# A change to a kernel

A Trainium2 kernel in raw Bass. Each change is traced through the code before it is run; then its result is given, and at the end why.

## The inputs

From the reference program:

~~~python
D_MODEL = 1024
BATCH = 1
SEQ = 1024
DEPTH = 2
DEC_BATCH = 8
DEC_SEQ = 8
PAST_LEN = 512
PAGE_SIZE = 128
N_MIXERS = 2
N_GDN = (DEPTH + 1) // 2
N_NSA = DEPTH // 2
GDN_HEADS = 8
GDN_DK = 128
GDN_DV = 128
GDN_CONV = 4
GDN_CHUNK = 64
GDN_QKV = GDN_HEADS * (2 * GDN_DK + GDN_DV)
GDN_IN = GDN_QKV + GDN_HEADS * GDN_DV + 2 * GDN_HEADS
NSA_HEADS = 16
NSA_KV_GROUPS = 2
NSA_HPG = NSA_HEADS // NSA_KV_GROUPS
NSA_DH = 64
NSA_KV_DIM = NSA_KV_GROUPS * NSA_DH
CMP_LEN = 32
CMP_STRIDE = 16
CMP_HID = 256
SEL_BLOCK = 64
SEL_TOP = 16
WINDOW = 512
Q_BLOCK = 128
NSA_IN = NSA_HEADS * NSA_DH + 6 * NSA_KV_DIM + 3 * NSA_HEADS
D_FF = ((-(-8 * D_MODEL // 3) + 255) // 256) * 256
RMS_EPS = 1e-6
L2_EPS = 1e-6
NEG_BIG = -1e30
kernel_name = 'hybrid_gdn_nsa_decoder_step'
~~~

The reference program's inputs, by name, type and shape:

~~~text
x_prompt: float32 [1, 1024, 1024]
x_sample: float32 [8, 8, 1024]
cache_nsa_kv: float32 [1, 40, 128, 4, 2, 64]
cache_nsa_win: float32 [1, 8, 512, 2, 2, 64]
state_gdn: float32 [1, 8, 8, 128, 128]
state_gdn_conv: float32 [1, 8, 3, 3072]
page_table: int32 [8, 4]
norm1_w: float32 [2, 1024]
norm2_w: float32 [2, 1024]
final_norm_w: float32 [1024]
gdn_w_in: float32 [1, 1024, 4112]
gdn_conv_w: float32 [1, 4, 3072]
gdn_A_log: float32 [1, 8]
gdn_dt_bias: float32 [1, 8]
gdn_norm_w: float32 [1, 128]
gdn_w_out: float32 [1, 1024, 1024]
nsa_w_in: float32 [1, 1024, 1840]
nsa_pe_k: float32 [1, 32, 64]
nsa_pe_v: float32 [1, 32, 64]
nsa_cmp_w1_k: float32 [1, 2048, 256]
nsa_cmp_w2_k: float32 [1, 256, 64]
nsa_cmp_w1_v: float32 [1, 2048, 256]
nsa_cmp_w2_v: float32 [1, 256, 64]
nsa_w_out: float32 [1, 1024, 1024]
ffn_w_in: float32 [2, 1024, 5632]
ffn_w_out: float32 [2, 2816, 1024]
~~~

## The kernel

This version passes the check below. Parts that the changes do not touch are left out, as marked.

~~~python
from contextlib import ExitStack
import numpy as np
import concourse.bass as bass
from concourse import mybir
F32 = mybir.dt.float32
I32 = mybir.dt.int32
ALU = mybir.AluOpType
ACT = mybir.ActivationFunctionType
AX = mybir.AxisListType
ds = bass.ds
P = 128
D = 1024
KD = D // P
TP = 1024
NB, TS = 8, 8
NS = NB * TS
NT = TP + NS
HG = 8
NC = TP // P
QKV = 3 * HG * P
PAST = 512
DFF = 2816
KF = DFF // P
NH = 16
DH = 64
NPG = 4
NPHYS = 40
NCMP = 63
NCMPS = 31
# ... lines 30 to 76 left out
def open_core(nc, ctx, io):
    c = Core()
    c.nc, c.io = nc, io
    c.n = 0
    c.open_sems = []
    def sb(name, cols):
        return ctx.enter_context(nc.sbuf_tensor(name, [P, cols], F32))
# ... lines 84 to 87 left out
    c.xnf = c.xn.rearrange("p k t -> p (k t)")
# ... lines 89 to 96 left out
    c.par = c.work[:, o + 1224:o + 1224 + 54 * HG]
    c.ps = ctx.enter_context(nc.psum_tensor("ps", [P, 4096], F32))
    c.pages = ctx.enter_context(nc.sbuf_tensor("pages", [1, NB * NPG], I32))
    c.at = 0
    return c
def const(c, name):
    o, w = CONST[name]
    return c.ct[:, o:o + w]
def take(c, cols):
    a = c.work[:, c.at:c.at + cols]
    c.at += cols
    assert c.at <= c.W, c.at
    return a
def bank(c, b, n=1):
    return c.ps[:, 512 * b:512 * (b + n)]
# ... lines 112 to 122 left out
def sems(nc, ctx, c, *names):
    c.n += 1
    new = [nc.alloc_semaphore(f"{n}_{c.n}") for n in names]
    c.open_sems += new
    return new
# ... lines 128 to 132 left out
def load_stage(c):
    nc, io = c.nc, c.io
    c.at = 0
    rows = take(c, 9 * D).rearrange("p (t d) -> p t d", t=9)
    cv = take(c, QKV)
    vec = take(c, 4 * P)
    with ExitStack() as ctx:
        ld, ldc, tr, ev, zero, cpy = sems(nc, ctx, c, "loaded", "consts_loaded", "turned", "evacuated", "zeroed", "zero2")
# ... lines 141 to 214 left out
def proj_stage(c, nk, tiles, src, rhs, wbuf, evac):
    nc = c.nc
    with ExitStack() as ctx:
        w0, w1, mm0, mm1, free0, free1 = sems(
            nc, ctx, c, "w0_loaded", "w1_loaded", "tile0_done", "tile1_done", "tile0_taken", "tile1_taken")
        wl, mmd, free = (w0, w1), (mm0, mm1), (free0, free1)
# ... lines 221 to 254 left out
def ffn_stages(c, layer):
    nc, io = c.nc, c.io
    c.at = 0
    hid = take(c, KF * NT)
# ... lines 259 to 317 left out
def gate_stage(c):
    nc, io = c.nc, c.io
# ... lines 320 to 326 left out
    par = c.par.rearrange("p (h q c) -> p q c h", h=HG, q=6)
# ... lines 328 to 330 left out
    with ExitStack() as ctx:
        ld, z, pm, step, a1, pg = sems(nc, ctx, c, "gate_inputs", "zeroed", "products", "vector_step", "scalar_step", "sums")
        with nc.Block() as block:
# ... lines 334 to 359 left out
            def _(act):
# ... lines 361 to 365 left out
                act.activation(t2, t2, ACT.Ln, bias=const(c, "one")).then_inc(a1, 1)
                act.wait_ge(step, 11)
                act.activation(par[:, TAIL], v(gs), ACT.Exp).then_inc(a1, 1)
                act.activation(par[:, ETOT], v(tot), ACT.Exp).then_inc(a1, 1)
            @block.vector
            def _(dve):
                dve.wait_ge(z, 3)
                dve.wait_ge(pm, 1)
# ... lines 374 to 386 left out
                dve.tensor_scalar(par[:, NBETA], par[:, BETA], -1.0, None, ALU.mult).then_inc(step, 1)
# ... lines 388 to 400 left out
                dve.tensor_copy(par[:, GCUM], v(gs)).then_inc(step, 1)
# ... lines 402 to 423 left out
def gdn_stage(c):
    nc, io = c.nc, c.io
# ... lines 426 to 445 left out
    def par(q, n, height):
# ... lines 447 to 454 left out
    def ps(base, g, k, height=None, width=None):
# ... lines 456 to 473 left out
    with ExitStack() as ctx:
        names = ["parked", "states_loaded", "states_stored", "state_out"] + [f"w{j}_loaded" for j in range(4)]
        (parked, s0l, sns, sto, *wl) = sems(nc, ctx, c, *names)
        (pj, hist, raw, conv, sil, sqd, ssd, rooted, nconv, kq, vz, lnd) = sems(
            nc, ctx, c, "tile_projected", "history_set", "tile_copied", "conv_done", "activated",
            "squared", "summed", "root_ready", "conv_rows_kept", "key_query_ready", "value_gate_ready", "log_taken")
        (p1, p2, p3, a1, v1, a2, v2, v3, mlr, pr, psr, yr, xr) = sems(
            nc, ctx, c, "turned_products", "query_key", "l_turned", "tail_keys", "differences", "decays", "l_and_scores",
            "x_begun", "l_masked", "p_product", "p_copied", "y_products", "x_updated")
        (ksr, rr, ur, usr, dsr, str_) = sems(nc, ctx, c, "key_state", "rhs_ready", "u_product", "u_copied", "state_product", "state_ready")
        (kss, kstc, kst2, rs, u2, us2, um2, o2, oc2, sn2) = sems(
            nc, ctx, c, "s_key_state", "s_copied", "s_turned", "s_rhs", "s_u", "s_u_copied", "s_u_spread", "s_out", "s_out_copied", "s_states")
        (oc, osq, oss, ort, yd, dc, pc, first_step) = sems(
            nc, ctx, c, "o_copied", "o_squared", "o_summed", "o_rooted", "y_done", "vector_chain", "params_copied", "first_conv_chain")
        with nc.Block() as block:
            @block.sync
            def _(sp):
                for s in (sto, sns):
                    sp.sem_inc(s, 1)
                sp.dma_start(park, c.xTf).then_inc(parked, 16)
                for j in range(4):
                    sp.dma_start(w[j], w_in[:, :, j * D:j * D + P]).then_inc(wl[j], 16)
                sp.dma_start(s0.rearrange("p (b v) -> p b v", b=NB), io["state_gdn"][0][:, 0].rearrange("b k v -> k b v")).then_inc(s0l, 16)
                for j in range(4):
                    sp.wait_ge(pj, j + 1)
                    sp.dma_start(w[j], w_in[:, :, P + j * D:2 * P + j * D]).then_inc(wl[j], 16)
                def head(i, more, weights):
                    if weights:
                        for j in range(4):
                            sp.wait_ge(pj, i * 4 + j + 5)
                            sp.dma_start(w[j], w_in[:, :, ds((i + 2) * P + j * D, P)]).then_inc(wl[j], 16)
                    sp.wait_ge(str_, i * 8 + 8)
                    sp.dma_start(io["out6"][0, 0][ds(i, 1)].rearrange("o k v -> k (o v)"), st[1]).then_inc(sto, 16)
# ... lines 507 to 509 left out
                    if more:
                        sp.dma_start(s0.rearrange("p (b v) -> p b v", b=NB),
                                     io["state_gdn"][0][:, ds(i + 1, 1)].rearrange("b o k v -> k (b o) v")).then_inc(s0l, 16)
# ... lines 513 to 519 left out
            def _(pe):
# ... lines 521 to 523 left out
                def tile_products(n, j, peeled):
                    pe.wait_ge(wl[j], n * 16 + 16)
# ... lines 526 to 540 left out
                def head(i, more):
# ... lines 542 to 566 left out
                            pe.transpose(ps(A, g, k, width=P), blk(kT, g, k, P), const(c, "ident"))
                        for k in range(n):
                            pe.transpose(ps(B, g, k, width=P), blk(vT, g, k, P), const(c, "ident"))
# ... lines 570 to 585 left out
                            mm = pe.transpose(ps(B, g, k), blk(e1, g, k), const(c, "ident")[0:r, 0:r])
# ... lines 587 to 621 left out
                    pe.transpose(c.ps[0:NS, B:B + P], kst, const(c, "ident")).then_inc(kst2, 1)
# ... lines 623 to 674 left out
            def _(act):
                act.wait_ge(parked, 16)
                act.sem_inc(ort, 1)
                def take_tile(n, j, peeled):
                    act.wait_ge(pj, n * 4 + j + 1)
                    (_, w0, acc), (o, w1, acc2) = proj_parts(c, PJ)
                    if j == 3:
                        act.activation(like(nxt[3][:, 0:w0], acc), acc, ACT.Copy).then_inc(raw, 1)
                        act.activation(nxt[3][:, o:o + w1], acc2, ACT.Copy).then_inc(raw, 1)
# ... lines 684 to 689 left out
                    act.activation(sview(cin, 3, TS), acc2[:, TP - o:].rearrange("p (b t) -> p b t", b=NB), ACT.Copy).then_inc(raw, 1)
# ... lines 691 to 694 left out
                def silus(n):
                    act.wait_ge(conv, n * 3 + 2)
                    act.activation(nxt[0], nxt[0], ACT.Silu).then_inc(sil, 1)
                    act.activation(nxt[1], nxt[1], ACT.Silu).then_inc(sil, 1)
# ... lines 699 to 706 left out
                def head(i, more):
                    turn = Turn(lambda j: take_tile(i + 1, j, False), more)
                    act.wait_ge(conv, i * 3 + 3)
                    act.activation(vT, nxt[2], ACT.Silu).then_inc(vz, 1)
                    act.wait_ge(yd, i + 1)
                    act.activation(zT, nxt[3], ACT.Silu).then_inc(vz, 1)
                    for gi, g in enumerate(GROUPS):
# ... lines 714 to 726 left out
                        if gi == 1:
# ... lines 728 to 736 left out
                            act.activation(oS[:, 512:TP], c.ps[:, C:C + 512], ACT.Copy).then_inc(oc, 1)
# ... lines 738 to 753 left out
                    act.activation(oS[:, TP:NT], c.ps[:, Dp:Dp + NS], ACT.Copy).then_inc(oc2, 1)
                    act.activation(osq_[:, TP:NT], c.ps[:, Dp:Dp + NS], ACT.Square).then_inc(osq, 1)
                    act.wait_ge(oss, i + 1)
                    for o, cnt, acc in proj_parts(c, 2):
                        act.activation(like(pp[:, o:o + cnt], acc), acc, ACT.Ln, bias=const(c, "eps"), scale=1.0 / P).then_inc(ort, 1)
# ... lines 759 to 770 left out
            def _(dve):
                dve.wait_ge(parked, 16)
                dve.sem_inc(sn2, 1)
                dve.sem_inc(yd, 1)
                CHAIN = 20
                def conv_tile(n, j, settle):
# ... lines 777 to 782 left out
                    for t in range(1, 4):
                        tap = cw[:, 3 * t + j:3 * t + j + 1]
                        dve.scalar_tensor_tensor(out=y, in0=cin[:, t:t + TP], scalar=tap, in1=y, op0=ALU.mult, op1=ALU.add)
                        ins = dve.scalar_tensor_tensor(out=ys, in0=sview(cin, t, TS), scalar=tap, in1=ys, op0=ALU.mult, op1=ALU.add)
                        if t < 3:
                            settle(ins)
                        else:
                            ins.then_inc(conv, 1)
                def head(i, more):
                    n_chain = [0]
                    def settle(ins):
                        n_chain[0] += 1
                        ins.then_inc(dc, 1)
# ... lines 796 to 802 left out
                    dve.tensor_copy(parh, c.par[:, ds(i * NPAR, NPAR)]).then_inc(pc, 1)
                    for j, dst in ((1, kT), (0, qT)):
                        dve.wait_ge(rooted, i * 2 + j + 1)
                        dve.tensor_tensor(dst, nxt[j], rq[j], ALU.mult).then_inc(kq, 1)
# ... lines 807 to 810 left out
                    for gi, g in enumerate(GROUPS):
# ... lines 812 to 816 left out
                        for k in range(g["n"]):
                            gc = par(GCUM, g["c0"] + k, g["r"])
                            dve.tensor_scalar(blk(e1, g, k), ps(C, g, k), gc, 0.0, ALU.subtract, ALU.max)
                            ins = dve.tensor_scalar(blk(e2, g, k), ps(C, g, k), gc, 0.0, ALU.subtract, ALU.min)
                        ins.then_inc(v1, 1)
# ... lines 822 to 841 left out
                        dve.tensor_tensor(grp(x, g), mask("ident", g), grp(x, g), ALU.subtract)
                        settle(dve.tensor_tensor(grp(xt, g), grp(lt, g), mask("mt1", g), ALU.mult))
                        dve.tensor_tensor(grp(xt, g), mask("ident", g), grp(xt, g), ALU.subtract).then_inc(v3, 1)
# ... lines 845 to 881 left out
                    for b in range(NB):
                        ins = dve.scalar_tensor_tensor(out=sn[:, b * P:(b + 1) * P], in0=s0[:, b * P:(b + 1) * P], scalar=eb[:, b:b + 1],
                                                       in1=c.ps[:, A + P * b:A + P * b + P], op0=ALU.mult, op1=ALU.add)
                    ins.then_inc(sn2, 1)
# ... lines 886 to 893 left out
                def settle_first(ins):
                    n_first[0] += 1
                    ins.then_inc(first_step, 1)
# ... lines 897 to 944 left out
    with ExitStack() as ctx:
        back, tr, ev, st_ = sems(nc, ctx, c, "residual_back", "turned", "evacuated", "conv_stored")
        with nc.Block() as block:
            @block.sync
            def _(sp):
                sp.dma_start(c.xTf, park).then_inc(back, 16)
                sp.wait_ge(ev, 24)
# ... lines 952 to 956 left out
            def _(pe):
                for n in range(24):
                    if n >= 8:
                        pe.wait_ge(ev, n - 7)
                    pe.transpose(bank(c, n % 8)[0:27, 0:P], c.newconv[:, n * 27:(n + 1) * 27], const(c, "ident")).then_inc(tr, 1)
            @block.vector
            def _(dve):
                for n in range(24):
                    dve.wait_ge(tr, n + 1)
                    dve.tensor_copy(conv_rows[0:27, n * P:(n + 1) * P], bank(c, n % 8)[0:27, 0:P]).then_inc(ev, 1)
# ... lines 967 to 969 left out
def final_stage(c):
    nc, io = c.nc, c.io
    norm_stage(c, 4, c.xn, 0)
    c.at = 0
    rows = take(c, 9 * D).rearrange("p (t d) -> p t d", t=9)
    jobs = [(t, k) for t in range(9) for k in range(KD)]
    with ExitStack() as ctx:
        tr, ev, st_ = sems(nc, ctx, c, "turned", "evacuated", "rows_stored")
        with nc.Block() as block:
            @block.tensor
            def _(pe):
                for n, (t, k) in enumerate(jobs):
                    if n >= 8:
                        pe.wait_ge(ev, n - 7)
                    r = P if t < 8 else NS
                    pe.transpose(bank(c, n % 8)[0:r, 0:P], c.xn[:, k, t * P:t * P + r], const(c, "ident")).then_inc(tr, 1)
            @block.vector
            def _(dve):
                for n, (t, k) in enumerate(jobs):
                    dve.wait_ge(tr, n + 1)
                    r = P if t < 8 else NS
                    dve.tensor_copy(rows[0:r, t, k * P:(k + 1) * P], bank(c, n % 8)[0:r, 0:P]).then_inc(ev, 1)
            @block.sync
            def _(sp):
                for t in range(9):
                    sp.wait_ge(ev, 8 * t + 8)
                    if t < 8:
                        sp.dma_start(io["out0"][0, t * P:(t + 1) * P, :], rows[:, t, :]).then_inc(st_, 16)
                    else:
                        sp.dma_start(io["out1"].rearrange("b t d -> (b t) d"), rows[0:NS, t, :]).then_inc(st_, 16)
# ... lines 1000 to 1002 left out
def nsa_buffers(c):
# ... lines 1004 to 1007 left out
    a.kvT = take(c, 6 * NT).rearrange("p (k t) -> p k t", k=6)
    a.rows = take(c, 9 * 6 * P).rearrange("p (t f) -> p t f", t=9)
    a.gates = take(c, 9 * 48).rearrange("p (t f) -> p t f", t=9)
    a.kc = take(c, 320)
    a.vcp = take(c, P)
    a.vcs = take(c, NB * P)
# ... lines 1014 to 1017 left out
def nsa_project(c, a):
    nc, io = c.nc, c.io
# ... lines 1020 to 1023 left out
    def q_src(m, j):
        return [(wb[j][:, :, g * DH:(g + 1) * DH], w_in[:, :, ds(m * DH + g * HG * DH, DH)]) for g in range(2)]
    def q_evac(dve, m, parts):
        for o, n, acc in parts:
            yield dve.tensor_scalar(like(a.qTf[:, ds(m * NT + o, n)], acc), acc, DH ** -0.5, None, ALU.mult)
    proj_stage(c, KD, HG, q_src, c.xn, wb, q_evac)
    kvf = a.kvT.rearrange("p k t -> p (k t)")
    def kv_evac(dve, m, parts):
        for o, n, acc in parts:
            yield dve.tensor_copy(like(kvf[:, ds(m * NT + o, n)], acc), acc)
    proj_stage(c, KD, 6, lambda m, j: [(wb[j], w_in[:, :, ds(m * P + D, P)])], c.xn, wb, kv_evac)
    park = nc.dram_tensor("decode_gates", (NS, 48), F32).ap()
    jobs = [(t, k) for t in range(9) for k in range(6)]
    with ExitStack() as ctx:
        wl, gm, gd, tr, ev, gst, vn, st = sems(nc, ctx, c, "gate_w_loaded", "gates_multiplied", "gates_done", "turned", "evacuated",
                                               "gates_parked", "new_rows_placed", "rows_stored")
        with nc.Block() as block:
            @block.sync
            def _(sp):
                sp.dma_start(wg, w_in[:, :, 1792:1840]).then_inc(wl, 16)
                sp.dma_start(io["out5"][0].rearrange("b r k g d -> b r (k g d)")[:, 0:PAST - TS],
                             io["cache_nsa_win"][0].rearrange("b r k g d -> b r (k g d)")[:, TS:PAST]).then_inc(st, 16)
# ... lines 1046 to 1051 left out
                sp.wait_ge(ev, len(jobs))
                for b in range(NB):
                    for n, k in enumerate((3, 5)):
                        o = (b * 2 + n) * P
                        sp.dma_start(a.vnew[0:TS, o:o + P], a.rows[b * TS:(b + 1) * TS, 8, k * P:(k + 1) * P]).then_inc(vn, 16)
                sp.dma_start(io["out2"][0, 0].rearrange("(t p) k g d -> p t (k g d)", p=P), a.rows[:, 0:8, 0:512]).then_inc(st, 16)
                sp.dma_start(io["out3"][0].rearrange("b t k g d -> (b t) (k g d)"), a.rows[0:NS, 8, 0:512]).then_inc(st, 16)
                sp.dma_start(io["out4"][0, 0].rearrange("(t p) k g d -> p t (k g d)", p=P), a.rows[:, 4:8, 512:768]).then_inc(st, 16)
                for b in range(NB):
                    sp.dma_start(io["out5"][0, b].rearrange("r k g d -> r (k g d)")[PAST - TS:PAST],
                                 a.rows[b * TS:(b + 1) * TS, 8, 512:768]).then_inc(st, 16)
                sp.wait_ge(st, 16 * (4 + NB))
                sp.wait_ge(vn, 16 * (NH + 2 * NB))
            @block.tensor
            def _(pe):
                pe.wait_ge(wl, 16)
                for t in range(9):
                    n = P if t < 8 else NS
                    for k in range(KD):
                        mm = pe.matmul(bank(c, 0)[0:n, 48 * t:48 * t + 48], c.xn[:, k, t * P:t * P + n], wg[:, k, :],
                                       start=(k == 0), stop=(k == KD - 1))
                mm.then_inc(gm, 1)
                for n, (t, k) in enumerate(jobs):
                    if n >= 7:
                        pe.wait_ge(ev, n - 6)
                    r = P if t < 8 else NS
                    pe.transpose(bank(c, 1 + n % 7)[0:r, 0:P], a.kvT[:, k, t * P:t * P + r], const(c, "ident")).then_inc(tr, 1)
            @block.scalar
            def _(act):
                act.wait_ge(gm, 1)
                act.activation(a.gates[:, 0:8, :], bank(c, 0)[:, 0:384].rearrange("p (t f) -> p t f", t=8), ACT.Sigmoid).then_inc(gd, 1)
                act.activation(a.gates[0:NS, 8, :], bank(c, 0)[0:NS, 384:432], ACT.Sigmoid).then_inc(gd, 1)
            @block.vector
            def _(dve):
                for n, (t, k) in enumerate(jobs):
# ... lines 1087 to 1196 stand in the diff
    qs = [a.kvT[:, n, 0:TP] for n in range(2)]
    pr = [take(c, 1024 + 640 + 64) for _ in range(2)]
    pts = [take(c, 512) for _ in range(2)]
    ot = [take(c, P) for _ in range(2)]
    nmax, rsum, rc, coef = take(c, 6), take(c, 6), take(c, 6), take(c, 6)
    QT = TP // P
    UNITS = [(i, g) for i in range(QT) for g in range(2)]
    NU = len(UNITS)
    NHALF = 2 * NU
    def blocks(k):
        i, g = UNITS[k // 2]
        w0 = max(0, i - 4)
        if k % 2 == 0:
            return [("s", n, 128 * n, P) for n in range(i + 1)]
        return [("w", n, 1024 + 128 * (n - w0), P) for n in range(w0, i + 1)] + [("c", 0, 1664, NCMP)]
    FLOW = []
    for k in range(NHALF):
        bl = blocks(k)
        FLOW += [(k, bl[n:n + 4]) for n in range(0, len(bl), 4)]
        if k % 4 == 1 and k > 4:
            FLOW.append(((k - 5) // 4, None))
    FLOW.append((QT - 1, None))
    NF = len(FLOW)
# ... lines 1220 to 1223 left out
    with ExitStack() as ctx:
        qc, sc, mx, ex, tr, kept, okept, pv, cb, dc, mc = sems(
            nc, ctx, c, "queries_copied", "scores_done", "maxima_ready", "probs_ready", "group_turned", "group_kept", "output_kept",
            "unit_multiplied", "combined", "vector_chain", "masked")
        with nc.Block() as block:
            @block.tensor
            def _(pe):
                def scores(t, k):
# ... lines 1232 to 1236 left out
                    for o in range(0, cols, 512):
                        m = min(512, cols - o)
                        mm = pe.matmul(c.ps[:, base + o:base + o + m], q, a.kvT[:, tile, w0 * P + o:w0 * P + o + m], start=True, stop=True)
                    if k % 2:
                        mm = pe.matmul(c.ps[:, W + 640:W + 640 + NCMP], q, a.kc[:, 0:NCMP], start=True, stop=True)
                    mm.then_inc(sc, 1)
                def products(t, x):
# ... lines 1244 to 1248 left out
                    pe.wait_ge(kept, t * NT_ + taken.index(x) + 1)
                    for m, b in enumerate(gr):
                        kind, kb, col, w = b
                        same = [y for y in blocks(k) if y[0] == kind]
                        br = "csw".index(kind)
                        v = a.vcp[0:NCMP, :] if kind == "c" else a.rows[:, kb, 384:512] if kind == "s" else a.rows[:, kb, 640:768]
# ... lines 1255 to 1257 left out
                with pe.Fori(0, HG) as t:
# ... lines 1259 to 1261 left out
                    for x, (k, gr) in enumerate(FLOW):
                        turned = c.ps[:, 2048 + 512 * (x % 2):2048 + 512 * (x % 2) + 512]
                        if gr is None:
# ... lines 1265 to 1267 left out
                            pe.transpose(turned[:, 0:P], ot[k % 2], const(c, "ident")).then_inc(tr, 1)
# ... lines 1269 to 1281 left out
                        mm.then_inc(tr, 1)
# ... lines 1283 to 1287 left out
            def _(act):
                def exps(t, k):
# ... lines 1290 to 1298 left out
                    else:
                        n = i + 1
                        act.activation(p[:, 0:n * P], c.ps[:, S:S + n * P], ACT.Exp, bias=nmax[:, o + 1:o + 2], accum_out=rsum[:, o + 1:o + 2]).then_inc(ex, 1)
                with act.Fori(0, HG) as t:
                    exps(t, 0)
                    exps(t, 1)
                    for k in range(NHALF):
                        for x in range(NF):
# ... lines 1307 to 1309 left out
                            act.wait_ge(tr, t * NF + x + 1)
                            src = c.ps[:, 2048 + 512 * (x % 2):2048 + 512 * (x % 2) + 512]
                            full = len(gr) - (gr[-1][0] == "c")
                            if full:
                                ins = act.activation(pts[x % 2][:, 0:full * P], src[:, 0:full * P], ACT.Copy)
                            if full < len(gr):
                                cols = slice(full * P, (full + 1) * P)
                                ins = act.activation(pts[x % 2][0:NCMP, cols], src[0:NCMP, cols], ACT.Copy)
                            ins.then_inc(kept, 1)
# ... lines 1319 to 1321 left out
            def _(dve):
# ... lines 1323 to 1347 left out
                with dve.Fori(0, HG) as t:
                    n_chain = [0]
                    def settle(ins):
                        n_chain[0] += 1
                        ins.then_inc(dc, 1)
                        dve.wait_ge(dc, t * CHAIN + n_chain[0])
                    def coefficients(u):
# ... lines 1355 to 1358 left out
                        ins = dve.tensor_tensor(coef[:, o:o + 3], rc[:, o:o + 3],
                                                a.gates.rearrange("p t f -> p (t f)")[:, ds(t * 3 + (i * 48 + g * 24), 3)], ALU.mult)
                        if u == 0 or u == 1:
                            settle(ins)
                            ins = dve.tensor_tensor(coef[:, o:o + 1], coef[:, o:o + 1], const(c, "row_has_cmp"), ALU.mult)
# ... lines 1364 to 1374 left out
                    def keep_output(x):
                        i = FLOW[x][0]
                        dve.wait_ge(tr, t * NF + x + 1)
                        dve.tensor_copy(c.xnf[:, ds(t * NT + i * P, P)], c.ps[:, 2048 + 512 * (x % 2):2048 + 512 * (x % 2) + P]).then_inc(okept, 1)
                    dve.tensor_copy(qs[0][0:DH, :], a.qTf[0:DH, ds(t * NT, TP)])
                    dve.tensor_copy(qs[1][DH:P, :], a.qTf[DH:P, ds(t * NT, TP)]).then_inc(qc, 1)
# ... lines 1381 to 1394 left out
def sample_attention(c, a):
    nc, io = c.nc, c.io
    c.at = a.free
    SK = PAST + TS
    kv = [take(c, NPG * 2 * P).rearrange("p (n f) -> p n f", n=NPG) for _ in range(2)]
# ... lines 1400 to 1409 left out
    pool_d = io["cache_nsa_kv"][0].rearrange("n p k g d -> n p (k g d)")
# ... lines 1411 to 1415 left out
    with ExitStack() as ctx:
        kl0, kl1, wnl, kt_, ktc, qc, sc, scp, mx, ex, cf, tr, ev, pv, cb, ot, od, vc, used = sems(
# ... lines 1418 to 1421 left out
        with nc.Block() as block:
            @block.gpsimd
            def _(pool):
                pool.sem_inc(pv, 1)
                with pool.Fori(0, NB // 2) as i:
                    for j in range(2):
                        pool.wait_ge(pv, i * 2 + 1)
                        for n in range(NPG):
                            page = pool.value_load(c.pages[0:1, ds(i * 8 + j * 4 + n, 1)], min_val=0, max_val=NPHYS - 1)
                            pool.dma_start(kv[j][:, n, :], pool_d[ds(page, 1), :, 256:512].rearrange("o p f -> p (o f)")).then_inc(kl[j], 16)
            @block.sync
            def _(sp):
                sp.dma_start(wn, win_d[0]).then_inc(wnl, 16)
                with sp.Fori(0, NB - 1) as b:
                    sp.wait_ge(pv, b + 2)
                    sp.dma_start(wn, win_d[ds(b + 1, 1)].rearrange("o p n f -> p (o n) f")).then_inc(wnl, 16)
            def product(pe, j, b, x):
                pe.wait_ge(ev, b * 3 + x + 1)
# ... lines 1440 to 1454 left out
            def _(pe):
                with pe.Fori(0, NB // 2) as i:
                    for j in range(2):
# ... lines 1458 to 1468 left out
                        for g in range(2):
                            rows = slice(g * DH, (g + 1) * DH)
# ... lines 1471 to 1473 left out
                            mm = pe.matmul(bank(c, 4)[rows, 2 * TS:2 * TS + NCMPS], qb[rows, :], kcb[rows, :], start=True, stop=True)
# ... lines 1475 to 1477 left out
                        for x, gr in enumerate(GR):
                            if x == 2:
                                pe.wait_ge(ev, b * 3 + 1)
                                pe.nop(nofuse=True)
                            for m, (kind, n, col, w) in enumerate(gr):
                                mm = pe.transpose(bank(c, 5 + x % 2)[0:w, m * P:(m + 1) * P], pb[:, col:col + w], const(c, "ident"))
                            mm.then_inc(tr, 1)
# ... lines 1485 to 1488 left out
                        pe.transpose(bank(c, 0)[:, 0:P], ob, const(c, "ident")).then_inc(ot, 1)
                        pe.wait_ge(od, b + 1)
            @block.vector
            def _(dve):
                CHAIN = 6
                with dve.Fori(0, NB) as b:
                    n_chain = [0]
                    def settle(ins):
                        n_chain[0] += 1
                        ins.then_inc(vc, 1)
                        dve.wait_ge(vc, b * CHAIN + n_chain[0])
                    dve.tensor_copy(qb.rearrange("p (h t) -> p h t", h=HG), a.qT[:, :, ds(b * TS + TP, TS)])
                    dve.tensor_copy(knew.rearrange("p (n t) -> p n t", n=2), a.kvT[:, 2:6:2, ds(b * TS + TP, TS)])
                    dve.tensor_copy(kcb, a.kc[:, ds(b * 32 + 64, NCMPS)])
                    dve.tensor_copy(vcb[0:NCMPS, :], a.vcs[0:NCMPS, ds(b * P, P)])
                    dve.tensor_copy(vnb[0:TS, :], a.vnew[0:TS, ds(b * (2 * P), 2 * P)]).then_inc(qc, 1)
# ... lines 1505 to 1507 left out
                    dve.tensor_copy(sb[:, 0:PAST], bank(c, 2))
                    dve.tensor_tensor(sb[:, PAST:SK], bank(c, 4)[:, 0:TS], const(c, "s_new_add"), ALU.add)
                    dve.tensor_tensor(sb[:, SK:SK + TS], bank(c, 3)[:, 0:TS], const(c, "s_far_add"), ALU.add)
                    dve.tensor_copy(sb[:, SK + TS:SK + PAST], bank(c, 3)[:, TS:PAST])
                    dve.tensor_tensor(sb[:, SK + PAST:2 * SK], bank(c, 4)[:, TS:2 * TS], const(c, "s_new_add"), ALU.add)
                    settle(dve.tensor_copy(sb[:, 2 * SK:], bank(c, 4)[:, 2 * TS:2 * TS + NCMPS]))
                    for br, (o, n) in enumerate(RANGE):
                        ins = dve.tensor_reduce(nmax[:, br:br + 1], sb[:, o:o + n], AX.X, ALU.max, negate=True)
                    ins.then_inc(mx, 1)
                    dve.wait_ge(ex, b + 1)
                    settle(dve.reciprocal(rc, rsum))
                    settle(dve.tensor_tensor(coef, rc, a.sgates[:, ds(b * 3, 3)], ALU.mult))
                    for x in range(3):
                        dve.wait_ge(tr, b * 3 + x + 1)
                        ws = [w for *_, w in GR[x]]
                        lo = 0
                        while lo < len(ws):
                            hi = lo
                            while hi < len(ws) and ws[hi] == ws[lo]:
                                hi += 1
                            ins = dve.tensor_copy(pts[x % 2][0:ws[lo], lo * P:hi * P], bank(c, 5 + x % 2)[0:ws[lo], lo * P:hi * P])
                            lo = hi
                        ins.then_inc(ev, 1)
                    dve.wait_ge(pv, b + 2)
                    acc = bank(c, 7)
                    settle(dve.tensor_scalar(ob[:, 0:DH], acc[:, 0:DH], coef[:, 0:1], None, ALU.mult))
                    for br in (1, 2):
                        settle(dve.scalar_tensor_tensor(out=ob[:, 0:DH], in0=acc[:, br * DH:(br + 1) * DH], scalar=coef[:, br:br + 1],
                                                        in1=ob[:, 0:DH], op0=ALU.mult, op1=ALU.add))
                    dve.tensor_copy(ob[:, DH:P], ob[:, 0:DH]).then_inc(cb, 1)
                    dve.wait_ge(ot, b + 1)
                    xo = c.xn[:, :, ds(b * TS + TP, TS)]
                    dve.tensor_copy(xo[0:DH], bank(c, 0)[0:DH, 0:NS].rearrange("p (h t) -> p h t", h=HG))
                    dve.tensor_copy(xo[DH:P], bank(c, 0)[DH:P, NS:P].rearrange("p (h t) -> p h t", h=HG)).then_inc(od, 1)
                    assert n_chain[0] == CHAIN, n_chain
            @block.scalar
            def _(act):
                with act.Fori(0, NB) as b:
                    act.wait_ge(mx, b + 1)
                    for br, (o, n) in enumerate(RANGE):
                        ins = act.activation(pb[:, o:o + n], sb[:, o:o + n], ACT.Exp, bias=nmax[:, br:br + 1], accum_out=rsum[:, br:br + 1])
                    ins.then_inc(ex, 1)
def nsa_layer(c):
# ... lines 1551 to 1558 stand in the diff
    wb = [take(c, KD * P).rearrange("p (k f) -> p k f", k=KD) for _ in range(2)]
    w_out = c.io["nsa_w_out"][0]
    def src(m, j):
        return [(wb[j][g * DH:(g + 1) * DH, :, :],
                 w_out[g * 512:(g + 1) * 512, ds(m * P, P)].rearrange("(h d) f -> d h f", d=DH)) for g in range(2)]
    out_stage(c, KD, src, c.xn, wb)
def hybrid_decoder_kernel(nc, io):
    with ExitStack() as ctx:
        c = open_core(nc, ctx, io)
        load_stage(c)
        norm_stage(c, 0, c.xn, 0)
        gate_stage(c)
        gdn_stage(c)
        ffn_stages(c, 0)
        recycle_semaphores(c)
        nsa_layer(c)
        recycle_semaphores(c)
        ffn_stages(c, 1)
        final_stage(c)
_INS = ['x_prompt', 'x_sample', 'cache_nsa_kv', 'cache_nsa_win', 'state_gdn', 'state_gdn_conv', 'page_table',
        'norm1_w', 'norm2_w', 'final_norm_w', 'gdn_w_in', 'gdn_conv_w', 'gdn_A_log', 'gdn_dt_bias', 'gdn_norm_w', 'gdn_w_out',
        'nsa_w_in', 'nsa_pe_k', 'nsa_pe_v', 'nsa_cmp_w1_k', 'nsa_cmp_w2_k', 'nsa_cmp_w1_v', 'nsa_cmp_w2_v', 'nsa_w_out',
        'ffn_w_in', 'ffn_w_out']
_OUTS = [(1, 1024, 1024), (8, 8, 1024), (1, 1, 1024, 4, 2, 64), (1, 8, 8, 4, 2, 64), (1, 1, 512, 2, 2, 64),
         (1, 8, 512, 2, 2, 64), (1, 1, 8, 128, 128), (1, 8, 8, 128, 128), (1, 1, 3, 3072), (1, 8, 3, 3072)]
def kernel(**inputs):
# ... lines 1585 to 1587 left out
    arrays, io = {}, {}
    for name in _INS:
        a = np.ascontiguousarray(inputs[name])
        arrays[f"in_{name}_dram"] = a
        io[name] = nc.dram_tensor(f"in_{name}_dram", a.shape, mybir.dt.from_np(a.dtype), kind="ExternalInput").ap()
    table = const_table()
    arrays["in_consts_dram"] = table
    io["consts"] = nc.dram_tensor("in_consts_dram", table.shape, F32, kind="ExternalInput").ap()
    for i, shape in enumerate(_OUTS):
        io[f"out{i}"] = nc.dram_tensor(f"out_{i}_dram", shape, F32, kind="ExternalOutput").ap()
# ... lines 1598 to 1600 left out
~~~

## The check

Each version is built for the chip and then run in the instruction-level simulator with its race detector on. The run must end, and the outputs must be finite and agree with the reference within bounds. A version can fail by a data race, a semaphore race, a deadlock, NaN or inf, wrong values, a read of memory that it has not written, or a refusal by the build. The simulator fills memory that was never written with NaN and refuses most reads of bytes that still belong to an earlier tile.

## Change 1, to the kernel above

~~~diff
--- before.py
+++ after.py
@@ -1087,110 +1087,151 @@
                     dve.wait_ge(tr, n + 1)
                     r = P if t < 8 else NS
                     dve.tensor_copy(a.rows[0:r, t, k * P:(k + 1) * P], bank(c, 1 + n % 7)[0:r, 0:P]).then_inc(ev, 1)
-def compress_stage(c, a, kind):
+def compress_stage(c, a):
     nc, io = c.nc, c.io
     c.at = a.free
-    pastT = take(c, NB * PAST + 32)
-    hid = take(c, 4 * 320).rearrange("p (n m) -> p n m", n=4)
-    w2 = take(c, 2 * DH).rearrange("p (n f) -> p n f", n=2)
-    ring = take(c, 8 * P).rearrange("p (s f) -> p s f", s=8)
-    pe_rows, bias = take(c, P), take(c, 4)
-    w1 = c.xnf[:, 0:8192].rearrange("p (l f) -> p l f", l=32)
-    name = "kv"[kind]
-    w1_d = io[f"nsa_cmp_w1_{name}"][0].rearrange("(l d) f -> d l f", d=DH)
-    w2_d = io[f"nsa_cmp_w2_{name}"][0].rearrange("(n p) f -> p n f", p=P)
-    pool_d = io["cache_nsa_kv"][0].rearrange("n p k g d -> n p k (g d)")
-    PIECES = 4
-    LP = 32 // PIECES
+    NPAIR = TP // 2 + NB * PAST // 2
+    NW = NPAIR // 8
+    LJ = 16
+    xp = take(c, 2 * (NPAIR + LJ)).rearrange("p (g n) -> p g n", g=2)
+    hid = take(c, 4 * NW).rearrange("p (n m) -> p n m", n=4)
+    w2 = take(c, 4 * DH).rearrange("p (k n f) -> p k n f", k=2, n=2)
+    bias = take(c, 4)
+    SLOTS = NB * NPG // 2
+    ring = c.xnf[:, 0:SLOTS * 256].rearrange("p (s q f) -> p s q f", s=SLOTS, q=2)
+    w1 = c.xnf[:, 4096:8192].rearrange("p (j f) -> p j f", j=LJ)
+    pos = c.xnf[0:LJ, 8192:8192 + 2 * P].rearrange("p (k f) -> p k f", k=2)
+    pool_d = io["cache_nsa_kv"][0].rearrange("n (t q) k f d -> n k t q (f d)", q=2)
+    PIECES, JOBS = 4, 11
+    LP = LJ // PIECES
     with ExitStack() as ctx:
         wl = sems(nc, ctx, c, *[f"w1_piece{q}_loaded" for q in range(PIECES)])
-        pgl = sems(nc, ctx, c, *[f"page{q}_loaded" for q in range(8)])
-        w2l, pel, tr, ev, pt, hm, bc, hd, om, od, z = sems(
-            nc, ctx, c, "w2_loaded", "positions_loaded", "pages_turned", "pages_kept", "positions_turned", "hidden_product", "bias_copied",
-            "hidden_done", "out_product", "out_copied", "pad_zeroed")
+        pgl = sems(nc, ctx, c, *[f"pages{q}_loaded" for q in range(4)])
+        w2l, pel, tr, kept, pm, bc, hd, om, od = sems(
+            nc, ctx, c, "w2_loaded", "positions_loaded", "turned", "pairs_kept", "piece_multiplied", "bias_copied",
+            "hidden_done", "out_product", "out_copied")
         with nc.Block() as block:
             @block.sync
             def _(sp):
-                sp.dma_start(w2, w2_d).then_inc(w2l, 16)
-                for g in range(2):
-                    sp.dma_start(pe_rows[0:32, g * DH:(g + 1) * DH], io[f"nsa_pe_{name}"][0]).then_inc(pel, 16)
-                for q in range(PIECES):
-                    for g in range(2):
-                        sp.dma_start(w1[g * DH:(g + 1) * DH, q * LP:(q + 1) * LP, :], w1_d[:, q * LP:(q + 1) * LP, :]).then_inc(wl[q], 16)
+                for kind, name in enumerate("kv"):
+                    sp.dma_start(pos[:, kind, :], io[f"nsa_pe_{name}"][0].rearrange("(j q) d -> j (q d)", q=2)).then_inc(pel, 16)
+                    sp.dma_start(w2[:, kind], io[f"nsa_cmp_w2_{name}"][0].rearrange("(n p) f -> p n f", p=P)).then_inc(w2l, 16)
+                for kind, name in enumerate("kv"):
+                    w1_d = io[f"nsa_cmp_w1_{name}"][0].rearrange("(j p) f -> p j f", p=P)
+                    for q in range(PIECES):
+                        if kind:
+                            sp.wait_ge(pm, q + 1)
+                        sp.dma_start(w1[:, q * LP:(q + 1) * LP, :], w1_d[:, q * LP:(q + 1) * LP, :]).then_inc(wl[q], 16)
             @block.gpsimd
             def _(pool):
-                pool.memset(hid[:, :, 63:64], 0.0).then_inc(z, 1)
-                pool.sem_inc(ev, 1)
-                with pool.Fori(0, 4) as i:
-                    for s in range(8):
-                        page = pool.value_load(c.pages[0:1, ds(i * 8 + s, 1)], min_val=0, max_val=NPHYS - 1)
-                        pool.wait_ge(ev, i * 8 + 1)
-                        pool.dma_start(ring[:, s, :], pool_d[ds(page, 1), :, kind, :].rearrange("o p f -> p (o f)")).then_inc(pgl[s], 16)
+                for kind in range(2):
+                    for q in range(4):
+                        if kind:
+                            pool.wait_ge(tr, 5 + 2 * q)
+                        with pool.Fori(0, 4) as i:
+                            for hf in range(2):
+                                page = pool.value_load(c.pages[0:1, ds(i * 2 + (q * 8 + hf), 1)], min_val=0, max_val=NPHYS - 1)
+                                dst = c.xnf[hf * 64:hf * 64 + 64, ds(i * 256 + q * 1024, 256)].rearrange("p (q f) -> p q f", q=2)
+                                pool.dma_start(dst, pool_d[ds(page, 1), kind].rearrange("o t q f -> (o t) q f")).then_inc(pgl[q], 16)
             @block.tensor
             def _(pe):
-                pe.wait_ge(pel, 32)
-                pe.transpose(bank(c, 7)[:, 0:32], pe_rows[0:32, :], const(c, "ident")[0:32, 0:32]).then_inc(pt, 1)
-                with pe.Fori(0, 4) as i:
-                    for s in range(8):
-                        pe.wait_ge(pgl[s], i * 16 + 16)
-                        if s % 4 == 0:
-                            pe.wait_ge(ev, i * 8 + 1)
-                        pe.transpose(bank(c, s // 4)[:, (s % 4) * P:(s % 4 + 1) * P], ring[:, s, :], const(c, "ident")).then_inc(tr, 1)
-                pe.wait_ge(ev, 34)
-                for l in range(32):
-                    if l % LP == 0:
-                        pe.wait_ge(wl[l // LP], 32)
-                    for g in range(2):
-                        rows = slice(g * DH, (g + 1) * DH)
-                        for hf in range(2):
-                            b = (g * 2 + hf) * 2
-                            wt = w1[rows, l, hf * P:(hf + 1) * P]
-                            pe.matmul(bank(c, b)[:, 0:NCMP], wt, a.kvT[rows, kind, l:l + 16 * (NCMP - 1) + 1:16], start=(l == 0), stop=(l == 31))
-                            mm = pe.matmul(bank(c, b + 1)[:, 0:257], wt, pastT[rows, l:l + 16 * 256 + 1:16], start=(l == 0), stop=(l == 31))
-                mm.then_inc(hm, 1)
+                def pairs(kind):
+                    pe.wait_ge(pel, 32)
+                    for n in range(JOBS):
+                        if n >= 4:
+                            pe.wait_ge(kept, kind * JOBS + n - 3)
+                        b = bank(c, 4 + n % 4)
+                        if n < 2:
+                            for q in range(2):
+                                mm = pe.matmul(b[q * DH:(q + 1) * DH, :], const(c, "ident")[:, n * DH:(n + 1) * DH], a.kvT[:, kind, q:TP:2],
+                                               start=True, stop=True)
+                        elif n == 2:
+                            mm = pe.transpose(b[:, 0:LJ], pos[:, kind, :], const(c, "ident")[0:LJ, 0:LJ])
+                        else:
+                            q, g = (n - 3) // 2, (n - 3) % 2
+                            pe.wait_ge(pgl[q], 128 * (kind + 1))
+                            for s in range(4):
+                                for par in range(2):
+                                    mm = pe.matmul(b[par * DH:(par + 1) * DH, s * P:(s + 1) * P],
+                                                   ring[:, 4 * q + s, par, g * DH:(g + 1) * DH], const(c, "ident"), start=True, stop=True)
+                        mm.then_inc(tr, 1)
+                def hidden(kind):
+                    pe.wait_ge(kept, (kind + 1) * JOBS)
+                    if kind:
+                        pe.wait_ge(hd, 1)
+                    for j in range(LJ):
+                        if j % LP == 0:
+                            pe.wait_ge(wl[j // LP], 16 * (kind + 1))
+                        for g in range(2):
+                            for hf in range(2):
+                                mm = pe.matmul(bank(c, g * 2 + hf)[:, 0:NW + 1], w1[:, j, hf * P:(hf + 1) * P], xp[:, g, j:j + 8 * NW + 1:8],
+                                               start=(j == 0), stop=(j == LJ - 1))
+                        if j % LP == LP - 1:
+                            mm.then_inc(pm, 1)
+                pairs(0)
+                hidden(0)
+                pairs(1)
                 pe.wait_ge(hd, 1)
-                pe.wait_ge(w2l, 16)
-                pe.wait_ge(z, 1)
-                if kind == 0:
+                pe.wait_ge(w2l, 32)
+                pe.wait_ge(kept, 2 * JOBS)
+                for g in range(2):
+                    for hf in range(2):
+                        mm = pe.matmul(bank(c, 4)[g * DH:(g + 1) * DH, 0:NW], w2[:, 0, hf, :], hid[:, g * 2 + hf, :],
+                                       start=(hf == 0), stop=(hf == 1))
+                mm.then_inc(om, 1)
+                hidden(1)
+                pe.wait_ge(hd, 2)
+                pe.wait_ge(od, 1)
+                for n in range(9):
+                    m, o = (NCMP, 0) if n == 0 else (NCMPS, 64 + 32 * (n - 1))
                     for g in range(2):
                         for hf in range(2):
-                            mm = pe.matmul(bank(c, 0)[g * DH:(g + 1) * DH, 0:320], w2[:, hf, :], hid[:, g * 2 + hf, :],
-                                           start=(hf == 0), stop=(hf == 1))
-                    mm.then_inc(om, 1)
-                else:
-                    for n in range(9):
-                        m, o = (NCMP, 0) if n == 0 else (NCMPS, 64 + 32 * (n - 1))
-                        for g in range(2):
-                            for hf in range(2):
-                                mm = pe.matmul(c.ps[0:m, 512 * (n // 4) + (n % 4) * P + g * DH:512 * (n // 4) + (n % 4) * P + (g + 1) * DH],
-                                               hid[:, g * 2 + hf, o:o + m], w2[:, hf, :], start=(hf == 0), stop=(hf == 1))
-                    mm.then_inc(om, 1)
+                            mm = pe.matmul(bank(c, 4 + n // 4)[0:m, (n % 4) * P + g * DH:(n % 4) * P + (g + 1) * DH],
+                                           hid[:, g * 2 + hf, o:o + m], w2[:, 1, hf, :], start=(hf == 0), stop=(hf == 1))
+                mm.then_inc(om, 1)
             @block.vector
             def _(dve):
-                with dve.Fori(0, 4) as i:
-                    for s in range(8):
-                        dve.wait_ge(tr, i * 8 + (s // 4 * 4 + 4))
-                        dve.tensor_copy(pastT[:, ds(i * 1024 + s * P, P)], bank(c, s // 4)[:, (s % 4) * P:(s % 4 + 1) * P]).then_inc(ev, 1)
-                dve.wait_ge(pt, 1)
-                dve.tensor_copy(pastT[:, NB * PAST:], bank(c, 7)[:, 0:32]).then_inc(ev, 1)
-                dve.wait_ge(hm, 1)
-                for n in range(4):
-                    ins = dve.tensor_copy(bias[:, n:n + 1], bank(c, 2 * n + 1)[:, 256:257])
-                ins.then_inc(bc, 1)
+                def keep_pairs(kind):
+                    if kind:
+                        dve.wait_ge(pm, PIECES)
+                    for n in range(JOBS):
+                        dve.wait_ge(tr, kind * JOBS + n + 1)
+                        b = bank(c, 4 + n % 4)
+                        if n < 2:
+                            dve.tensor_copy(xp[:, n, 0:512], b).then_inc(kept, 1)
+                        elif n == 2:
+                            dve.tensor_copy(xp[:, 0, NPAIR:], b[:, 0:LJ])
+                            dve.tensor_copy(xp[:, 1, NPAIR:], b[:, 0:LJ]).then_inc(kept, 1)
+                        else:
+                            q, g = (n - 3) // 2, (n - 3) % 2
+                            dve.tensor_copy(xp[:, g, 512 * (q + 1):512 * (q + 2)], b).then_inc(kept, 1)
+                def keep_bias(kind):
+                    dve.wait_ge(pm, PIECES * (kind + 1))
+                    if kind:
+                        dve.wait_ge(hd, 1)
+                    for n in range(4):
+                        ins = dve.tensor_copy(bias[:, n:n + 1], bank(c, n)[:, NW:NW + 1])
+                    ins.then_inc(bc, 1)
+                keep_pairs(0)
+                keep_bias(0)
+                keep_pairs(1)
                 dve.wait_ge(om, 1)
-                if kind == 0:
-                    dve.tensor_copy(a.kc, bank(c, 0)[:, 0:320]).then_inc(od, 1)
-                else:
-                    dve.tensor_copy(a.vcp[0:NCMP, :], c.ps[0:NCMP, 0:P])
-                    dve.tensor_copy(a.vcs[0:NCMPS, 0:3 * P], c.ps[0:NCMPS, P:4 * P])
-                    dve.tensor_copy(a.vcs[0:NCMPS, 3 * P:], c.ps[0:NCMPS, 4 * P:9 * P]).then_inc(od, 1)
+                dve.tensor_copy(a.kc, bank(c, 4)[:, 0:NW]).then_inc(od, 1)
+                keep_bias(1)
+                dve.wait_ge(om, 2)
+                dve.tensor_copy(a.vcp[0:NCMP, :], bank(c, 4)[0:NCMP, 0:P])
+                dve.tensor_copy(a.vcs[0:NCMPS, 0:3 * P], bank(c, 4)[0:NCMPS, P:4 * P])
+                dve.tensor_copy(a.vcs[0:NCMPS, 3 * P:7 * P], bank(c, 5)[0:NCMPS, :])
+                dve.tensor_copy(a.vcs[0:NCMPS, 7 * P:], bank(c, 6)[0:NCMPS, 0:P]).then_inc(od, 1)
             @block.scalar
             def _(act):
-                act.wait_ge(bc, 1)
-                for n in range(4):
-                    act.activation(hid[:, n, 0:NCMP], bank(c, 2 * n)[:, 0:NCMP], ACT.Silu, bias=bias[:, n:n + 1])
-                    ins = act.activation(hid[:, n, 64:320], bank(c, 2 * n + 1)[:, 0:256], ACT.Silu, bias=bias[:, n:n + 1])
-                ins.then_inc(hd, 1)
+                for kind in range(2):
+                    act.wait_ge(bc, kind + 1)
+                    if kind:
+                        act.wait_ge(om, 1)
+                    for n in range(4):
+                        ins = act.activation(hid[:, n, :], bank(c, n)[:, 0:NW], ACT.Silu, bias=bias[:, n:n + 1])
+                    ins.then_inc(hd, 1)
 def prompt_attention(c, a):
     nc = c.nc
     c.at = a.free
@@ -1551,8 +1592,7 @@
     norm_stage(c, 1, c.xn, 0)
     a = nsa_buffers(c)
     nsa_project(c, a)
-    compress_stage(c, a, 0)
-    compress_stage(c, a, 1)
+    compress_stage(c, a)
     prompt_attention(c, a)
     sample_attention(c, a)
     c.at = a.free
~~~

### Trace

1. The diff, in order.
 - `compress_stage(c, a)` replaces two calls and handles both kinds in one block.
 - SBUF: `xp` (2 x 1,552 words a partition) replaces `pastT`. `hid` stays 4x320, `w2` grows to both kinds, and `ring`, `w1` and `pos` move into `c.xnf`.
 - Semaphores: `wl[4]`, `pgl[4]`, `w2l`, `pel`, `tr`, `kept`, `pm`, `bc`, `hd`, `om`, `od`.
 - sync: position and `w2` loads, then `w1` pieces gated by `pm`. gpsimd: page loads in four groups, gated by `tr`.
 - PE: `pairs`, `hidden`, output products; banks 4-7 for turns, 0-3 for hidden, 4-6 for outputs.
 - vector: `keep_pairs`, `keep_bias`, output copies. scalar: Silu for each kind.
 - `nsa_layer`: one call.

2. Shapes. NPAIR = 512 + 2048 = 2560, NW = 320, LJ = 16. `xp` takes 2*(2560+16) = 5,152 words, correcting the figure in step 1. `hid` 1,280, `w2` 256, `bias` 4: total 6,692. The old total was 4,128+1,280+128+1,024+128+4 = 6,692. Equal, so space closes. `xnf` has 8*1088 = 8,704 columns; `ring` uses 0-4095, `w1` 4096-8191 (16*256), `pos` 8192-8447. They are disjoint and inside.

3. Does anything still need `c.xn`? The old code overwrote columns 0-8191 with `w1`, and `prompt_attention` writes `c.xnf` in `keep_output`. Both readers of `xn` (the projections and gate products) lie in `nsa_project`, whose block ends first. Columns 8192-8447 are new, but belong to the same dead data.

4. Pair layout. Row pair j of token pair n is (2n, 2n+1); 128 partitions hold q*64+d. `w1_d` "(j p) f -> p j f" with p=128 gives partition (l%2)*64+d, j=l//2, which matches. Position rows "(j q) d -> j (q d)" give 16 x 128, turned to partition (q d). Consistent. Window w starts at token 16w, pair 8w, reading pair 8w+j: `xp[:, g, j:j + 8 * NW + 1:8]` gives 321 columns, last j+2560, maximum 2575 = last column of 2576. Column 320 reads `xp[2560+j]`, the position, so bias equals w1 dot pos. Good.

5. Prompt windows: w=0..62 use pairs up to 62*8+15 = 511. Window 63 mixes prompt and sample data, finite garbage, never used if `kc[:,0:63]` and 64+32b offsets are read. Sample b occupies pairs 512+256b, window 64+32b, 31 valid, matching `b * 32 + 64`. Bytes 63 and each 32nd window hold finite values.

6. Prompt turn jobs n=0,1: lhsT = `ident[:, n*64:(n+1)*64]` [128 x 64], rhs = `kvT[:, kind, q:TP:2]` 512 columns. Output row m = kvT row n*64+m, at partitions q*64. Correct: group n, parity q. Slice `q:TP:2` at q=1 gives 512. Output partitions 0-63 or 64-127, one bank of 512 words. `start=True` clears only the written quadrants, and both writes are complete products, so nothing is lost. K=128 for both, so both use the same row tile.

7. Page jobs: group q holds slots 4q..4q+3. Slot s holds two pages: hf 0 on partitions 0-63, hf 1 on 64-127. Pool: `i*256 + q*1024`, so slot 4q+i; page index `i*2 + q*8 + hf` = 2*(4q+i)+hf. In `pool_d` "n (t q) k f d -> n k t q (f d)": t=64, q=2, 128 features. Page dims: cache row has 4 kinds x 2 groups x 64, so indexing `[ds(page,1), kind]` gives o t q (f d). Destination [64, 2, 128]. Partition t = token pair t. Matmul lhsT = `ring[:, slot, par, g*64..]` [128 x 64], rhs ident: out[m, col] = ring[col, m], so column is pair within the two pages. 128 columns per slot, four slots = 512 = bank. Copied to `xp[:, g, 512*(q+1):...]`, q=0..3 reaching 2560. Two pages = 128 pairs; a sample of 4 pages = 256 pairs. Good.

8. Does an integer index expression hold? `ds(i*256 + q*1024, 256)` is a dynamic SBUF destination on 64 partitions starting at 0 or 64. The passing code uses dynamic SBUF slices on compute engines and a dynamic DRAM page on pool. A dynamic SBUF destination on a pool DMA is not shown in the printed lines; the Trainium skill says entry 0 of the DGE table is the SBUF base, so an SBUF address reached through that table exists. Open residue only. The `rearrange` of the 256 columns into "p (q f)" follows the slicing, a form also used on dynamic slices elsewhere (`ds(i+1, 1)` then rearrange).

9. Page semaphore counts. Per group: 4 trips x 2 halves x 16 = 128. PE waits `128 * (kind + 1)`: the full total of all loads issued on that semaphore for that kind, and the kind 1 loads into group q are gated by `tr >= 5 + 2q`. Job numbers of group q are 3+2q and 4+2q, so `tr` after the second is 5+2q. Exactly both reads of the group are complete. PE matmuls complete in program order, so `tr` at that count covers them. Could kind 1 increments satisfy kind 0's wait of 128 early? They come only after `tr` passed the kind 0 jobs, which followed that wait. Closed.

10. Weight pieces: each piece is 16 in kind 0, 32 after kind 1. Kind 1's load of q waits `pm >= q+1`, the last matmul reading piece q. Columns `q*LP` rows match `j//LP`. `pm` in kind 0 reaches 4. Closed. `pel`: two loads, 32 in all, one wait of 32. `w2l` likewise 32.

11. Transpose turn banks: n uses bank 4+n%4, PE at n>=4 waits `kept >= kind*11 + n-3`, the copy of job n-4. For kind 1, n=0..3 there is no such wait in `pairs`, so banks 4-7 must be free of kind 0 jobs 7..10. `hidden(0)` waits `kept >= 11` earlier on PE. Closed. Job 2 keeps twice but counts once on the second copy; in-order vector completion covers the first.

12. Kind 1 `keep_pairs` overwrites `xp` after `pm >= 4`, the last reads of kind 0 hidden. Vector's `keep_bias(0)` comes between, also needing `pm >= 4`. Deadlock question: PE `pairs(1)` needs `kept` 12.., served by vector after `keep_bias(0)`, which needs only `pm` 4. Pool groups need `tr`, reached. Closed.

13. After `pairs(1)` PE waits `hd >= 1`, `kept >= 22`, and writes bank 4 rows. Kind 1 jobs used bank 4 at n=0,4,8, all kept. `hid` of kind 0 read here. `om`=1. Then `hidden(1)` writes banks 0-3: their readers are scalar (hd 1) and vector bias (bc 1, which scalar waited before hd). PE waits `hd >= 1`. Closed. The bias write of kind 1 waits `hd >= 1`, as Silu 0 read the old one. Scalar overwrites `hid` after `om >= 1`. Closed.

14. Bank collision: vector reads `bank(c, n)` bias while scalar reads? Scalar waits `bc`, vector has finished. Vector then copies banks 4-7 while PE writes others: PE on bank 4+(n%4) only after its keep. During `hidden(0)` PE is on 0-3, vector idle. Closed. Outputs kind 1: banks 4, 5, 6; PE waits `od >= 1`, after the kc copy of bank 4.

15. Value outputs: n=0..3 bank 4, 4..7 bank 5, 8 bank 6. Copies: `vcs[0:3P]` from bank 4 columns P-4P, `3P:7P` bank 5, `7P:` bank 6 first P. Correct. Two open `start` groups never interleave: each hf pair is consecutive, disjoint columns. Completed neighbours lose only bits.

16. `hid` column 63 is now written by Silu over 320 columns, from finite window 63, so the dropped memset is covered. kc column 63 is unused or finite. The end of block: pool has no residual reads; `wl` and `pgl` are all consumed by PE. `kept` is complete too, and the last `od` increment is on vector, in the block itself.

17. Same-engine read after write on vector: the bias and xp copies feed other engines through `bc`, `kept`. Write after write in `xp[:, 0/1, NPAIR:]` is disjoint. `od` to scalar or `prompt_attention` passes the block boundary.

18. Legality: `pos` transpose takes [16,128] with identity 16x16, output [128,16]. fp32 moving 512 fits a bank; strided moving with step 8 x 321 columns fits. The DMA's DRAM rearrange "n (t q) k f d -> n k t q (f d)" merges adjacent f, d; the destination's last run is 128 contiguous. `hd` counts 1 per kind from the last Silu, and scalar completion is in order.

19. Weighing. The riskiest new access is the refill of `ring` for kind 1 while PE may still turn kind 0; `pool.wait_ge(tr, 5 + 2 * q)` closes it. Residue lies in the dynamic SBUF destination of the pool DMA. The forecast is a pass.

Verdict before the run: it passes the check (chance of passing: 82 in 100).

### Result

The version passed the check.

## Why change 1 passed

A near version failed with a semaphore race:

~~~text
SemaphoreRace: PE (I-5638) waits for semaphore $133 w2_loaded_22 >= 16, which can be met by SP (I-4867) (incremented it to 16) and also by SP (I-4876) (incremented it to 32): on hardware the wait may pass after either.
~~~

From that version to this one:

~~~diff
--- before.py
+++ after.py
@@ -1116,4 +1116,5 @@
                 for kind, name in enumerate("kv"):
                     sp.dma_start(pos[:, kind, :], io[f"nsa_pe_{name}"][0].rearrange("(j q) d -> j (q d)", q=2)).then_inc(pel, 16)
+                    sp.dma_start(w2[:, kind], io[f"nsa_cmp_w2_{name}"][0].rearrange("(n p) f -> p n f", p=P)).then_inc(w2l, 16)
                 for kind, name in enumerate("kv"):
                     w1_d = io[f"nsa_cmp_w1_{name}"][0].rearrange("(j p) f -> p j f", p=P)
@@ -1122,5 +1123,4 @@
                             sp.wait_ge(pm, q + 1)
                         sp.dma_start(w1[:, q * LP:(q + 1) * LP, :], w1_d[:, q * LP:(q + 1) * LP, :]).then_inc(wl[q], 16)
-                    sp.dma_start(w2[:, kind], io[f"nsa_cmp_w2_{name}"][0].rearrange("(n p) f -> p n f", p=P)).then_inc(w2l, 16)
             @block.gpsimd
             def _(pool):
@@ -1173,5 +1173,5 @@
                 pairs(1)
                 pe.wait_ge(hd, 1)
-                pe.wait_ge(w2l, 16)
+                pe.wait_ge(w2l, 32)
                 pe.wait_ge(kept, 2 * JOBS)
                 for g in range(2):
@@ -1182,5 +1182,4 @@
                 hidden(1)
                 pe.wait_ge(hd, 2)
-                pe.wait_ge(w2l, 32)
                 pe.wait_ge(od, 1)
                 for n in range(9):
~~~

The place most easily broken is the `w2` load. `pe.wait_ge(w2l, 32)` stands before the first `w2` product, and both `w2` loads are issued at the start of the sync queue, each adding 16. Only both loads together give 32, so the wait has one meaning, and it covers kind 1 as well.

In the near version each load stood after its kind's `w1` pieces, and PE waited for 16 before the kind 0 product. Kind 1's load is held back only by `sp.wait_ge(pm, q + 1)`, and `pm` reaches 4, all that these waits ask for, with `hidden(0)`, before PE reaches that wait. Both loads can therefore be in flight. The message says so: I-4867 brings `w2_loaded` to 16, I-4876 to 32, and `>= 16` can be met by either.

The rule comes from the message. The Trainium skill's DMA page gives the reason on the chip: a DMA's sixteen increments arrive separately, so two DMAs in flight on one semaphore can fill a count before the first has landed.

`wl` and `pgl` also serve both kinds, but their kind 1 loads wait on `pm` or `tr`, which PE raises only after passing its kind 0 wait.

The trace in hindsight. The forecast was right. Step 10 decides it, though `w2l` gets only "`w2l` likewise 32": the total equals the one wait, but the step does not ask what a wait of 16 would have allowed. Step 19 ranked the `ring` refill as the riskiest access; the near run points to `w2l`.

Step 1's "2 x 1,552 words" is false: 2 x 2,576, as step 2 put right. Its "`ring`, `w1` and `pos` move into `c.xnf`" is false for `w1`, which the old code already kept there in columns 0-8191, as step 3 says. Step 10's "one wait of 32" for `pel` is false: `pairs` runs twice, so PE meets it twice, both at the full total.

Step 8 rested on a guess about a dynamic SBUF destination on the Pool DMA; the pass settles that the build and simulator take it. Step 5's condition on `kc` is met by both printed reads, `a.kc[:, 0:NCMP]` and `a.kc[:, ds(b * 32 + 64, NCMPS)]`; that no other read exists rests on left-out lines.

To carry over. When a change merges two passes that load through one semaphore, check for each wait below the final total whether a later DMA on that semaphore is ordered neither after the wait nor after the increments that the wait counts.
